# A change to a kernel

A Trainium2 kernel in Tile for eight cores. Each change is traced through the code before it is run; then its result is given, and at the end why.

## The inputs

From the reference program:

~~~python
D_MODEL = 1024
BATCH = 1
SEQ = 1024
DEPTH = 1
N_HEADS = 16
HEAD_DIM = D_MODEL // N_HEADS
D_ATTN = N_HEADS * HEAD_DIM
BLOCK_Q = 128
SB_SCALE = HEAD_DIM ** -0.5
POOL_WINDOWS = (2, 4, 8, 16)
N_POOL_GROUPS = len(POOL_WINDOWS)
D_POOL = D_MODEL
POOL_GROUP_DIM = D_POOL // N_POOL_GROUPS
SPLITS = (D_ATTN, D_ATTN, D_ATTN, D_ATTN, D_POOL, D_POOL, D_MODEL, D_MODEL)
IN_COLS = sum(SPLITS)
EPS = 1e-6
kernel_name = "hybrid_stickbreak_pool_block"
_drawn_inputs = setup_float32
def setup_float32(seed: int = 0) -> dict:
    key = jax.random.key(0)
    ks = jax.random.split(key, 13)
    f32 = jnp.float32
    nrm = lambda k, shape, s: jax.random.normal(k, shape, f32) * s
    return {
        "x": nrm(ks[0], (BATCH, SEQ, D_MODEL), 1.0),
        "c": nrm(ks[1], (BATCH, D_MODEL), 1.0),
        "norm_gain": 1.0 + nrm(ks[2], (DEPTH, D_MODEL), 0.05),
        "w_ada": nrm(ks[3], (DEPTH, D_MODEL, 3 * D_MODEL), 0.5 * D_MODEL ** -0.5),
        "b_ada": nrm(ks[4], (DEPTH, 3 * D_MODEL), 0.01),
        "w_in": nrm(ks[5], (DEPTH, D_MODEL, IN_COLS), D_MODEL ** -0.5),
        "pool_w": nrm(ks[6], (DEPTH, N_POOL_GROUPS, POOL_GROUP_DIM, POOL_GROUP_DIM), POOL_GROUP_DIM ** -0.5),
        "pool_scale": 1.0 + nrm(ks[7], (DEPTH, D_POOL), 0.1),
        "w_branch_a": nrm(ks[8], (DEPTH, D_ATTN, D_MODEL), D_ATTN ** -0.5),
        "w_branch_b": nrm(ks[9], (DEPTH, D_POOL, D_MODEL), D_POOL ** -0.5),
        "w_out": nrm(ks[10], (DEPTH, D_MODEL, D_MODEL), D_MODEL ** -0.5),
        "final_gain": 1.0 + nrm(ks[11], (D_MODEL,), 0.05),
    }
def setup_float32(seed=0):
    import zlib
    import numpy as np
    out = dict(_drawn_inputs(seed))
    spreads = {}
    factors = {'norm_gain': 5.294, 'b_ada': 8.0, 'pool_scale': 5.329}
    for name, (base, spread) in spreads.items():
        noise = np.random.default_rng([zlib.crc32(name.encode()), seed]).standard_normal(out[name].shape)
        drawn = base * np.exp(spread * noise) if base else spread * noise
        out[name] = __import__('jax').numpy.asarray(drawn.astype(out[name].dtype))
    for name, factor in factors.items():
        out[name] = (out[name] * factor).astype(out[name].dtype)
    return out
def setup_inputs():
    return {k: jnp.asarray(v).astype(jnp.bfloat16) for k, v in setup_float32(0).items()}
~~~

## The kernel

This version passes the check below.

~~~python
from contextlib import ExitStack
import ml_dtypes
import numpy as np
from concourse import bass, mybir
from concourse.libnrt import PhysicalAddress, get_dma_mask_from_physical, logical_to_physical_core_id
BF = mybir.dt.bfloat16
F32 = mybir.dt.float32
AL = mybir.AluOpType
AF = mybir.ActivationFunctionType
EPS = 1e-6
ALL = ("core_a", "core_b", "hbm")
def input_shard_spec():
    return {
        "x": (None, ALL, None),
        "w_ada": (None, None, ALL),
        "b_ada": (None, ALL),
        "pool_scale": (None, ALL),
    }
def _bands():
    out = np.zeros((4, 128, 3, 128), np.float32)
    for g, win in enumerate((2, 4, 8, 16)):
        for t in range(128):
            for tp in range(128):
                if t - win < tp <= t:
                    out[g, tp, 0, t] = 1.0 / min(t + 1, win)
                    out[g, tp, 1, t] = 1.0 / win
                if t - win < tp - 128:
                    out[g, tp, 2, t] = 1.0 / win
            out[g, t, 0, t] -= 1.0
            out[g, t, 1, t] -= 1.0
    return out.astype(ml_dtypes.bfloat16)
def _pairsum():
    p = np.arange(128)
    return ((p[:, None] % 32) == (p[None, :] % 32)).astype(np.float32)
def kernel(tc, ins, outs):
    nc = tc.nc
    x, w_in = ins["x"], ins["w_in"]
    out = outs[0]
    sp, act, dve, pe, pool_e = nc.sync, nc.scalar, nc.vector, nc.tensor, nc.gpsimd
    bands_d = nc.inline_tensor(_bands(), name="bands")
    pair_d = nc.inline_tensor(_pairsum(), name="pairs")
    def after(load, producer, why="order of the DMA queue"):
        tc.add_manual_dep(load.ins, producer.ins.name, mybir.DependencyInfo(mybir.DependencyClass.Sync, mybir.DependencyReason.DATA), reason=why)
    with ExitStack() as st:
        cp = st.enter_context(tc.sbuf_pool(name="cp", bufs=1))
        wk = st.enter_context(tc.sbuf_pool(name="wk", bufs=3))
        pa = st.enter_context(tc.psum_pool(name="pa", bufs=2))
        pt = st.enter_context(tc.psum_pool(name="pt", bufs=2))
        st_k = ExitStack()
        pkq = st_k.enter_context(tc.psum_pool(name="pkq", bufs=4))
        modg = cp.tile([128, 8, 3], F32, name="modg")
        hg = [cp.tile([128, 8, 128], BF, name=f"hg{k}") for k in range(8)]
        dT = cp.tile([128, 8, 128], BF, name="dT")
        zb_all = cp.tile([128, 8, 128], BF, name="zb_all")
        sm_all = [cp.tile([128, 8, 128], BF, name=f"sm_all{g}") for g in range(2)]
        ga_all = cp.tile([128, 8, 128], BF, name="ga_all")
        y_all = [cp.tile([128, 8, 256], BF, name=f"y_all{i}") for i in range(4)]
        cst = cp.tile([8, 128], BF, name="cst")
        vst = cp.tile([12, 128], BF, name="vst")
        xo = cp.tile([128, 1024], BF, name="xo")
        wada = cp.tile([128, 8, 384], BF, name="wada")
        W = cp.tile([128, 8, 8, 128], BF, name="W")
        bands = cp.tile([128, 3, 128], BF, name="bands")
        pairs = cp.tile([128, 128], F32, name="pairs")
        w_ba = cp.tile([128, 8, 1024], BF, name="w_ba")
        w_bb = cp.tile([128, 8, 1024], BF, name="w_bb")
        w_o = cp.tile([128, 8, 1024], BF, name="w_o")
        pw = cp.tile([128, 4, 2, 256], BF, name="pw")
        fg = cp.tile([128, 256], BF, name="fg")
        ET = mybir.EngineType
        st2 = ExitStack()
        st2.enter_context(tc.manual_schedule(engines={ET.SP, ET.Activation, ET.DVE, ET.PE, ET.Pool}))
        warm = cp.tile([128, 1], F32, name="warm")
        epst = cp.tile([128, 1], F32, name="epst")
        zt = cp.tile([128, 512], BF, name="zt")
        dve.memset(zt[:], 0.0)
        dve.memset(warm[:], 1.0)
        dve.memset(epst[:], EPS)
        cmask = cp.tile([128, 1024], BF, name="cmask")
        dve.memset(cmask[:, 0:896], 0.0)
        dve.memset(cmask[:, 896:1024], 1.0)
        act.dma_start(out=cst[:], in_=ins["c"][0].rearrange("(a b) -> a b", a=8))
        act.activation(warm[:], warm[:], AF.Sqrt)
        sp.dma_start(out=xo[:], in_=x[0])
        sp.dma_start(out=wada[:], in_=ins["w_ada"][0].rearrange("(k p) c -> p k c", p=128))
        pid = nc.sync.partition_id()
        wv = w_in[0].rearrange("(k p) (g c) -> p k g c", p=128, g=8)
        def load_w(g, k0, nk):
            src = wv[:, k0:k0 + nk, g, bass.ds(pid * 128, 128)]
            return sp.dma_start(out=W[:, k0:k0 + nk, g, :], in_=src)
        kq_loads = [[load_w(1, k, 2), load_w(0, k, 2)] for k in range(0, 8, 2)]
        for g in (2, 3, 4, 5, 7, 6):
            load_w(g, 0, 8)
        sp.dma_start(out=bands[:], in_=bands_d[bass.ds(pid // 2, 1)].rearrange("a p j t -> (a p) j t"))
        sp.dma_start(out=pw[:], in_=ins["pool_w"][0].rearrange("g (k p) d -> p g k d", p=128))
        for wt_, nm in ((w_bb, "w_branch_b"), (w_o, "w_out"), (w_ba, "w_branch_a")):
            src = ins[nm][0].rearrange("(k p) d -> p k d", p=128)
            for i in range(4):
                sp.dma_start(out=wt_[:, 2 * i:2 * i + 2], in_=src[:, 2 * i:2 * i + 2])
        sp.dma_start(out=pairs[:], in_=pair_d[:])
        for c in range(4):
            sp.dma_start(out=fg[c * 32:(c + 1) * 32, :], in_=ins["final_gain"][None, c * 256:(c + 1) * 256].to_broadcast([32, 256]))
        ident = cp.tile([128, 128], BF, name="ident")
        pool_e.memset(ident[:], 0.0)
        pool_e.affine_select(out=ident[:], in_=ident[:], compare_op=AL.not_equal, fill=1.0, base=0, pattern=[[-1, 128]], channel_multiplier=1)
        pool_e.dma_start(out=vst[0:8, :], in_=ins["norm_gain"][0].rearrange("(a b) -> a b", a=8))
        pool_e.dma_start(out=vst[8:11, :], in_=ins["b_ada"][0].rearrange("(a b) -> a b", a=3))
        pool_e.dma_start(out=vst[11:12, :], in_=ins["pool_scale"][:, :])
        pool_e.affine_select(out=cmask[:, 896:1024], in_=cmask[:, 896:1024], compare_op=AL.is_ge, fill=0.0, base=0, pattern=[[1, 128]], channel_multiplier=-1)
        NOM = 6
        oms = [cp.tile([128, 1025], F32, name=f"om{i}") for i in range(NOM)]
        for t in oms:
            pool_e.memset(t[:, 1024:1025], 1.0)
        ones = cp.tile([128, 128], BF, name="ones")
        pool_e.memset(ones[:], 1.0)
        cc = st.enter_context(tc.collective(
            replica_groups=[list(range(8))],
            shared_outs=[modg[:], *[t[:] for t in hg], dT[:], zb_all[:], *[t[:] for t in sm_all], ga_all[:], *[t[:] for t in y_all]],
            sems=23))
        S = list(cc.sems)
        sqj = wk.tile([128, 1024], BF, name="w", bufs=4)
        ssq = cp.tile([128, 2], F32, name="ssq")
        rst = cp.tile([128, 1], F32, name="rst")
        sgc = cp.tile([128, 8], F32, name="sgc")
        sc = cp.tile([128, 8], BF, name="sc")
        cT = cp.tile([128, 8], F32, name="cT")
        vT = cp.tile([128, 12], F32, name="vT")
        pwm = pkq.tile([128, 512], F32, name="k")
        def warm_up(n, w=512):
            for _ in range(n):
                pe.matmul(pwm[:, 0:w], lhsT=zt[:, 0:128], rhs=zt[:, 0:w], start=True, stop=True)
        warm_up(5)
        ptc = pa.tile([128, 8], BF, name="acc")
        pe.transpose(ptc[:], cst[:], ident[0:8, 0:8])
        act.activation(sqj[:, 0:512], xo[:, 0:512], AF.Square, accum_out=ssq[:, 0:1])
        dve.tensor_tensor_reduce(sqj[:, 512:1024], xo[:, 512:1024], xo[:, 512:1024], 1.0 / 1024, EPS, AL.mult, AL.add, ssq[:, 1:2])
        dve.tensor_copy(cT[:], ptc[:])
        act.activation(rst[:], ssq[:, 0:1], AF.Sqrt, scale=1.0 / 1024, bias=ssq[:, 1:2])
        dve.reciprocal(rst[:], rst[:])
        act.activation(sgc[:], cT[:], AF.Sigmoid)
        xn = wk.tile([128, 1024], BF, name="w", bufs=4)
        pxT0 = pt.tile([128, 2, 128], BF, name="wt")
        pxT = pt.tile([128, 6, 128], BF, name="wt")
        for sl in (slice(0, 256), slice(256, 1024)):
            dve.tensor_scalar(xn[:, sl], xo[:, sl], rst[:], None, AL.mult)
        warm_up(3)
        warm_up(2, 128)
        for k in range(8):
            pe.transpose(pxT0[:, k, :] if k < 2 else pxT[:, k - 2, :], xn[:, k * 128:(k + 1) * 128], ident[:])
        hs = [cp.tile([128, 2, 128], BF, name=f"hs{i}") for i in range(4)]
        ev = [None] * 4
        ev[0] = dve.tensor_copy(hs[0][:], pxT0[:])
        dve.tensor_tensor(sc[:], cT[:], sgc[:], AL.mult)
        ev[1] = act.copy(hs[1][:], pxT[:, 0:2, :])
        ev[2] = dve.tensor_copy(hs[2][:], pxT[:, 2:4, :])
        ev[3] = act.copy(hs[3][:], pxT[:, 4:6, :])
        ptv = pa.tile([128, 12], BF, name="acc")
        pe.transpose(ptv[:], vst[:], ident[0:12, 0:12])
        dve.tensor_copy(vT[:], ptv[:])
        pm = pa.tile([128, 3], F32, name="acc")
        for j in range(3):
            for k in range(8):
                pe.matmul(pm[:, j:j + 1], lhsT=wada[:, k, j * 128:(j + 1) * 128], rhs=sc[:, k:k + 1], start=(k == 0), stop=(k == 7))
        mods = cp.tile([128, 3], F32, name="mods")
        emod = dve.tensor_tensor(mods[:], pm[:], vT[:, 8:11], AL.add)
        def send_h(i):
            cc.remote_dma_broadcast_einops(hg[i][:], hs[i // 2][:, i % 2, :], remote_sem=S[13 + i], repeat="R p t -> S p R t")
            cc.wait_inc(S[13 + i], 16, acquire=[hg[i][:]])
        send_h(0)
        cc.remote_dma_broadcast_einops(modg[:], mods[:], remote_sem=S[0], repeat="R p f -> S p R f")
        cc.wait_inc(S[0], 16, acquire=[modg[:]])
        for i in range(1, 8):
            send_h(i)
        for i, e in ((2, emod), (3, emod)):
            for ld in kq_loads[i]:
                after(ld, e)
        mg = modg[:].rearrange("p r i -> p (r i)")
        warm_up(6)
        Am = cp.tile([128, 8], F32, name="Am")
        dve.scalar_tensor_tensor(Am[:], mg[:, 8:16], 1.0, vT[:, 0:8], AL.add, AL.mult)
        def hT(k, r0, n):
            return hg[k][:, r0:r0 + n, :]
        for k in range(8):
            dve.tensor_scalar(hT(k, 0, 8), hT(k, 0, 8), Am[:, k:k + 1], mg[:, k:k + 1], AL.mult, AL.add)
        diag = wk.tile([128, 8, 128], BF, name="wT", bufs=4)
        for k in range(8):
            pool_e.tensor_scalar(diag[:, k, :], ident[:], mg[:, 16 + k:17 + k], None, AL.mult)
        for t in y_all:
            pool_e.memset(t[:].bitcast(F32), 0.0)
        kT = [cp.tile([128, 512], BF, name=f"kT{h}") for h in range(2)]
        qT = [cp.tile([128, 512], BF, name=f"qT{h}") for h in range(2)]
        pkqs = [(p_, pkq.tile([128, 512], F32, name="k"), g, hf) for p_, g, hf in ((kT[0], 1, 0), (kT[1], 1, 1), (qT[1], 0, 1), (qT[0], 0, 0))]
        for k in range(8):
            for _, p_, g, hf in pkqs:
                pe.matmul(p_[:], lhsT=W[:, k, g, :], rhs=hT(k, 4 * hf, 4), start=(k == 0), stop=(k == 7))
        for (d, p_, g, hf), eng in zip(pkqs, (dve.tensor_copy, act.copy, dve.tensor_copy, act.copy)):
            eng(d[:], p_[:])
        st_k.close()
        st_z = ExitStack()
        pz = st_z.enter_context(tc.psum_pool(name="pz", bufs=2))
        vt = [cp.tile([128, 4, 128], BF, name=f"vt{b}") for b in range(2)]
        ut = [cp.tile([128, 4, 128], BF, name=f"ut{b}") for b in range(2)]
        sza = cp.tile([128, 1024], BF, name="sza")
        szb = cp.tile([128, 1024], BF, name="szb")
        sm = [cp.tile([128, 2, 512], BF, name=f"sm{g}") for g in range(2)]
        dTo = cp.tile([128, 1024], BF, name="dTo")
        gate = cp.tile([128, 1024], BF, name="gate")
        def tok_units(g, dst):
            for b0 in range(0, 8, 4):
                p_ = pa.tile([128, 4, 128], F32, name="acc")
                for b in range(b0, b0 + 4):
                    for k in range(8):
                        pe.matmul(p_[:, b - b0, :], lhsT=hT(k, b, 1), rhs=W[:, k, g, :], start=(k == 0), stop=(k == 7))
                    if b == b0 + 1:
                        yield
                act.copy(dst[b0 // 4][:], p_[:])
                yield
        def proj_units(g, finish):
            for hf in range(2):
                p_ = pa.tile([128, 512], F32, name="acc")
                for k in range(8):
                    pe.matmul(p_[:], lhsT=W[:, k, g, :], rhs=hT(k, 4 * hf, 4), start=(k == 0), stop=(k == 7))
                    if k == 3:
                        yield
                finish(p_, hf)
                yield
        def silu_into(dst, scale=None):
            def finish(p_, hf):
                sg = wk.tile([128, 512], F32, name="sg", bufs=2)
                act.activation(sg[:], p_[:], AF.Sigmoid)
                d = dst[:, hf * 512:(hf + 1) * 512]
                if scale is None:
                    dve.tensor_tensor(d, p_[:], sg[:], AL.mult)
                else:
                    dve.scalar_tensor_tensor(d, p_[:], scale, sg[:], AL.mult, AL.mult)
            return finish
        def sig_into(g):
            def finish(p_, hf):
                act.activation(sm[g][:, hf, :], p_[:], AF.Sigmoid)
            return finish
        def pool_units():
            for hf in range(2):
                p_ = pa.tile([128, 512], F32, name="acc")
                for i in range(4):
                    b = 4 * hf + i
                    pe.matmul(p_[:, i * 128:(i + 1) * 128], lhsT=ut[hf][:, i, :], rhs=bands[:, 0 if b == 0 else 1, :], start=True, stop=(b == 0))
                    if b:
                        pe.matmul(p_[:, i * 128:i * 128 + 16], lhsT=ut[(b - 1) // 4][:, (b - 1) % 4, :], rhs=bands[:, 2, 0:16], start=False, stop=True)
                act.copy(dTo[:, hf * 512:(hf + 1) * 512], p_[:])
            yield
        def gate_units():
            for c in range(2):
                pg = pa.tile([128, 512], F32, name="acc")
                for k in range(4):
                    pe.matmul(pg[:, k * 128:(k + 1) * 128], lhsT=ones[:], rhs=diag[:, c * 4 + k, :], start=True, stop=True)
                act.copy(gate[:, c * 512:(c + 1) * 512], pg[:])
            yield
        def a2a(dst, src, sem):
            cc.remote_dma_broadcast_einops(dst[:], src[:].rearrange("p (s t) -> p s t", s=8), remote_sem=sem, rearrange="R p S t -> S p R t")
            cc.wait_inc(sem, 16, acquire=[dst[:]])
        def all_units():
            yield from tok_units(2, vt)
            yield from proj_units(3, silu_into(sza))
            yield from tok_units(4, ut)
            zb = proj_units(5, silu_into(szb, vT[:, 11:12]))
            for _ in range(2):
                yield next(zb)
            yield from pool_units()
            yield from zb
            yield from gate_units()
            yield from proj_units(7, sig_into(1))
            yield from proj_units(6, sig_into(0))
        units = all_units()
        done = [0]
        def fill(n):
            for _ in range(n):
                next(units, None)
                done[0] += 1
        def fill_to(n):
            fill(n - done[0])
        gao = cp.tile([128, 1024], BF, name="gao")
        cnt = [0]
        ws = {}
        wTs = {}
        def front(qb):
            if qb < 0:
                return
            n = (qb + 1) * 128
            zs = [pz.tile([128, 1024], F32, name="z") for _ in range(2)]
            for kb0 in range(0, qb + 1, 4):
                m = min(4, qb + 1 - kb0) * 128
                for h in range(2):
                    hp = slice(h * 64, (h + 1) * 64)
                    pe.matmul(zs[h][:, kb0 * 128:kb0 * 128 + m], lhsT=qT[qb // 4][hp, qb % 4 * 128:(qb % 4 + 1) * 128], rhs=kT[kb0 // 4][hp, 0:m], start=True, stop=True)
            ws[qb] = []
            for h in range(2):
                om = oms[cnt[0] % NOM]
                cnt[0] += 1
                lo = 1024 - n
                act.activation(om[:, lo:1024], zs[h][:, 0:n], AF.Sigmoid, scale=-0.125)
                rv = om[:, lo:1024][:, ::-1]
                dve.tensor_tensor_scan(out=rv, data0=rv, data1=cmask[:, lo:1024][:, ::-1], initial=1.0, op0=AL.mult, op1=AL.max)
                w = wk.tile([128, 1024], BF, name="w", bufs=4)
                pool_e.tensor_tensor(w[:, 0:n], om[:, lo + 1:1025], om[:, lo:1024], AL.subtract)
                ws[qb].append(w)
        def turn(qb):
            wTs[qb] = []
            for h in range(2):
                pw_ = pt.tile([128, 8, 128], BF, name="wt")
                for kb in range(qb + 1):
                    pe.transpose(pw_[:, kb, :], ws[qb][h][:, kb * 128:(kb + 1) * 128], ident[:])
                wT = wk.tile([128, 8, 128], BF, name="wT", bufs=4)
                (act.copy if h == 0 or qb > 3 else dve.tensor_copy)(wT[:, 0:qb + 1, :], pw_[:, 0:qb + 1, :])
                wTs[qb].append(wT)
        def av(qb):
            o = pa.tile([128, 128], F32, name="acc")
            for kb in range(qb + 1):
                for h in range(2):
                    hp = slice(h * 64, (h + 1) * 64)
                    pe.matmul(o[hp, :], lhsT=vt[kb // 4][:, kb % 4, hp], rhs=wTs[qb][h][:, kb, :], start=(kb == 0), stop=(kb == qb))
            dve.tensor_tensor(gao[:, qb * 128:(qb + 1) * 128], o[:], sza[:, qb * 128:(qb + 1) * 128], AL.mult)
        fill(1)
        front(7)
        fill(3)
        front(6)
        fill(4)
        front(5)
        for qb, n1, n2 in ((7, 2, 0), (6, 2, 0), (5, 2, 0), (4, 2, 0), (3, 1, 0), (2, 1, 0), (1, 1, 0), (0, 1, 0)):
            turn(qb)
            fill(n1)
            front(qb - 3)
            av(qb)
            fill(n2)
            if qb == 3:
                a2a(dT, dTo, S[5])
            if qb == 1:
                a2a(zb_all, szb, S[6])
        a2a(ga_all, gao, S[7])
        for k in range(8):
            dve.tensor_tensor(w_o[:, k, :], w_o[:, k, :], gate[:], AL.mult)
        fill_to(22)
        a2a(sm_all[1], sm[1].rearrange("p a b -> p (a b)"), S[8])
        fill(2)
        st_z.close()
        pc = st.enter_context(tc.psum_pool(name="pc", bufs=4))
        gb = [cp.tile([128, 4, 128], BF, name=f"gb{i}") for i in range(2)]
        for i in range(2):
            pmx = pc.tile([128, 4, 128], F32, name="c")
            for m in range(4 * i, 4 * i + 4):
                for kk in range(2):
                    pe.matmul(pmx[:, m - 4 * i, :], lhsT=pw[:, m // 2, kk, (m % 2) * 128:(m % 2 + 1) * 128], rhs=dT[:, (m // 2) * 2 + kk, :], start=(kk == 0), stop=(kk == 1))
            dve.tensor_tensor(gb[i][:], pmx[:], zb_all[:, 4 * i:4 * i + 4], AL.mult)
        fill(20)
        a2a(sm_all[0], sm[0].rearrange("p a b -> p (a b)"), S[12])
        act.activation(warm[:], warm[:], AF.Sqrt)
        parts = [slice(0, 96), slice(96, 128)]
        pbs = [cp.tile([128, 4, 128], F32, name=f"pbs{i}") for i in range(2)]
        mrg = [[cp.tile([128, 4, p_.stop - p_.start], BF, name=f"mrg{h}{i}") for i in range(2)] for h, p_ in enumerate(parts)]
        def branch_b(i):
            ps = pc.tile([128, 4, 128], F32, name="c")
            for m in range(4 * i, 4 * i + 4):
                for k in range(8):
                    pe.matmul(ps[:, m - 4 * i, :], lhsT=w_bb[:, k, m * 128:(m + 1) * 128], rhs=gb[k // 4][:, k % 4, :], start=(k == 0), stop=(k == 7))
            dve.tensor_tensor(pbs[i][:], ps[:], sm_all[1][:, 4 * i:4 * i + 4], AL.mult)
        def branch_a(h, i):
            ts_ = parts[h]
            n = ts_.stop - ts_.start
            ms = slice(4 * i, 4 * i + 4)
            ps = pc.tile([128, 4, n], F32, name="c")
            for m in range(4 * i, 4 * i + 4):
                for k in range(8):
                    pe.matmul(ps[:, m - 4 * i, :], lhsT=w_ba[:, k, m * 128:(m + 1) * 128], rhs=ga_all[:, k, ts_], start=(k == 0), stop=(k == 7))
            mt = wk.tile([128, 4, 96], F32, name="mt", bufs=2)
            dve.tensor_tensor(mt[:, :, 0:n], ps[:], sm_all[0][:, ms, ts_], AL.mult)
            dve.tensor_tensor(mrg[h][i][:], mt[:, :, 0:n], pbs[i][:, :, ts_], AL.add)
        py = {}
        def project(j, ks):
            t0 = 32 * j
            if j not in py:
                py[j] = (pa if j < 2 else pc).tile([128, 256], F32, name="acc" if j < 2 else "c")
                for c in range(4):
                    pe.matmul(py[j][c * 32:(c + 1) * 32, :], lhsT=ident[:, t0:t0 + 32], rhs=xo[:, c * 256:(c + 1) * 256], start=True, stop=False)
            m0 = t0 % 96
            for k in ks:
                for c in range(4):
                    pe.matmul(py[j][c * 32:(c + 1) * 32, :], lhsT=mrg[j // 3][k // 4][:, k % 4, m0:m0 + 32], rhs=w_o[:, k, c * 256:(c + 1) * 256], start=False, stop=(k == 7))
        ysum = [cp.tile([128, 1], F32, name=f"ysum{j}") for j in range(4)]
        def square(j):
            ysq = wk.tile([128, 256], BF, name="ysq", bufs=2)
            act.activation(ysq[:], py[j][:], AF.Square, accum_out=ysum[j][:])
        def finish(j):
            pss = pt.tile([128, 1], F32, name="wt")
            pe.matmul(pss[:], lhsT=pairs[:], rhs=ysum[j][:], start=True, stop=True)
            rs = wk.tile([128, 1], F32, name="rs", bufs=2)
            act.activation(rs[:], pss[:], AF.Sqrt, scale=1.0 / 1024, bias=epst[:])
            dve.reciprocal(rs[:], rs[:])
            dve.scalar_tensor_tensor(y_all[j][:, 0, :], py[j][:], rs[:], fg[:], AL.mult, AL.mult)
        sends = [(0, 0, 128, S[9]), (1, 0, 128, S[10]), (2, 0, 128, S[11]), (3, 0, 64, S[21]), (3, 64, 128, S[22])]
        def gather():
            for arm in tc.SwitchCoreId([ET.Pool]):
                rank = arm.logical % 8
                root = logical_to_physical_core_id(arm.logical - rank, arm.node_id_4)
                to = PhysicalAddress.from_phys(root, node_id=arm.node_id_4)
                assert to.rid == arm.pa.rid
                for j, p0, p1, sem in sends:
                    if rank:
                        cc.remote_dma(y_all[j][p0:p1, rank, :], y_all[j][p0:p1, 0, :], remote_sem=sem, pid=to.pnc, routing_id=to.rid, dma_engine_mask=get_dma_mask_from_physical(arm.pa.phys, root))
                    else:
                        peers = [logical_to_physical_core_id(arm.logical + r, arm.node_id_4) for r in range(1, 8)]
                        cc.wait_inc(sem, sum(get_dma_mask_from_physical(p, root).bit_count() for p in peers), acquire=[y_all[j][p0:p1, 1:8]])
        branch_b(0)
        branch_b(1)
        branch_a(0, 0)
        branch_a(0, 1)
        project(0, range(4))
        branch_a(1, 0)
        project(0, range(4, 8))
        square(0)
        project(1, range(8))
        square(1)
        finish(0)
        branch_a(1, 1)
        finish(1)
        project(2, range(8))
        square(2)
        project(3, range(8))
        finish(2)
        square(3)
        finish(3)
        gather()
        ov = out[0].rearrange("(r t) d -> t r d", t=128)
        for j in range(4):
            for c in range(4):
                sp.dma_start(out=ov[32 * j:32 * j + 32, :, c * 256:(c + 1) * 256], in_=y_all[j][c * 32:(c + 1) * 32])
        st2.close()
~~~

## The check

Each version is built for the chip and then run in the instruction-level simulator with its race detector on. The run must end, and the outputs must be finite and agree with the reference within bounds. A version can fail by a data race, a semaphore race, a deadlock, NaN or inf, wrong values, a read of memory that it has not written, or a refusal by the build. The simulator fills memory that was never written with NaN and refuses most reads of bytes that still belong to an earlier tile. Tile gives a tile its slot at its first write; tiles of one tag take their slots in the order in which the code first writes them, while other ready work may be reordered; a deadlock over slots is found when the kernel is built.

## Change 1, to the kernel above

~~~diff
--- before.py
+++ after.py
@@ -72,12 +72,12 @@
         st2.enter_context(tc.manual_schedule(engines={ET.SP, ET.Activation, ET.DVE, ET.PE, ET.Pool}))
         warm = cp.tile([128, 1], F32, name="warm")
         epst = cp.tile([128, 1], F32, name="epst")
-        zt = cp.tile([128, 512], BF, name="zt")
-        dve.memset(zt[:], 0.0)
+        cmask = cp.tile([128, 1024], BF, name="cmask")
+        dve.memset(cmask[:, 0:512], 0.0)
+        zt = cmask
         dve.memset(warm[:], 1.0)
         dve.memset(epst[:], EPS)
-        cmask = cp.tile([128, 1024], BF, name="cmask")
-        dve.memset(cmask[:, 0:896], 0.0)
+        dve.memset(cmask[:, 512:896], 0.0)
         dve.memset(cmask[:, 896:1024], 1.0)
         act.dma_start(out=cst[:], in_=ins["c"][0].rearrange("(a b) -> a b", a=8))
         act.activation(warm[:], warm[:], AF.Sqrt)
@@ -118,7 +118,7 @@
             shared_outs=[modg[:], *[t[:] for t in hg], dT[:], zb_all[:], *[t[:] for t in sm_all], ga_all[:], *[t[:] for t in y_all]],
             sems=23))
         S = list(cc.sems)
-        sqj = wk.tile([128, 1024], BF, name="w", bufs=4)
+        sqj = wk.tile([128, 1024], BF, name="w", bufs=6)
         ssq = cp.tile([128, 2], F32, name="ssq")
         rst = cp.tile([128, 1], F32, name="rst")
         sgc = cp.tile([128, 8], F32, name="sgc")
@@ -138,7 +138,7 @@
         act.activation(rst[:], ssq[:, 0:1], AF.Sqrt, scale=1.0 / 1024, bias=ssq[:, 1:2])
         dve.reciprocal(rst[:], rst[:])
         act.activation(sgc[:], cT[:], AF.Sigmoid)
-        xn = wk.tile([128, 1024], BF, name="w", bufs=4)
+        xn = wk.tile([128, 1024], BF, name="w", bufs=6)
         pxT0 = pt.tile([128, 2, 128], BF, name="wt")
         pxT = pt.tile([128, 6, 128], BF, name="wt")
         for sl in (slice(0, 256), slice(256, 1024)):
@@ -175,7 +175,7 @@
             for ld in kq_loads[i]:
                 after(ld, e)
         mg = modg[:].rearrange("p r i -> p (r i)")
-        warm_up(6)
+        warm_up(7)
         Am = cp.tile([128, 8], F32, name="Am")
         dve.scalar_tensor_tensor(Am[:], mg[:, 8:16], 1.0, vT[:, 0:8], AL.add, AL.mult)
         def hT(k, r0, n):
@@ -205,56 +205,77 @@
         sm = [cp.tile([128, 2, 512], BF, name=f"sm{g}") for g in range(2)]
         dTo = cp.tile([128, 1024], BF, name="dTo")
         gate = cp.tile([128, 1024], BF, name="gate")
+        T = {"pe": 0.0, "act": 1.3, "dve": 1.5, "pool": 0.0}
+        def on(eng, dur, ready=0.0):
+            T[eng] = max(T[eng], ready) + dur
+            return T[eng]
+        acc_free = [0.0, 0.0]
+        def acc_tile(shape):
+            acc_free.sort()
+            T["pe"] = max(T["pe"], acc_free.pop(0))
+            return pa.tile(shape, F32, name="acc")
         def tok_units(g, dst):
             for b0 in range(0, 8, 4):
-                p_ = pa.tile([128, 4, 128], F32, name="acc")
+                p_ = acc_tile([128, 4, 128])
                 for b in range(b0, b0 + 4):
                     for k in range(8):
                         pe.matmul(p_[:, b - b0, :], lhsT=hT(k, b, 1), rhs=W[:, k, g, :], start=(k == 0), stop=(k == 7))
-                    if b == b0 + 1:
+                    if b % 2:
+                        on("pe", 1.08)
+                        if b == b0 + 3:
+                            act.copy(dst[b0 // 4][:], p_[:])
+                            acc_free.append(on("act", 0.5, T["pe"] + 0.15))
                         yield
-                act.copy(dst[b0 // 4][:], p_[:])
-                yield
         def proj_units(g, finish):
             for hf in range(2):
-                p_ = pa.tile([128, 512], F32, name="acc")
+                p_ = acc_tile([128, 512])
                 for k in range(8):
                     pe.matmul(p_[:], lhsT=W[:, k, g, :], rhs=hT(k, 4 * hf, 4), start=(k == 0), stop=(k == 7))
-                    if k == 3:
+                    if k % 4 == 3:
+                        on("pe", 1.08)
+                        if k == 7:
+                            finish(p_, hf)
                         yield
-                finish(p_, hf)
-                yield
         def silu_into(dst, scale=None):
             def finish(p_, hf):
-                sg = wk.tile([128, 512], F32, name="sg", bufs=2)
+                sg = wk.tile([128, 512], BF, name="sg", bufs=2)
+                zc = wk.tile([128, 512], BF, name="zc", bufs=2)
                 act.activation(sg[:], p_[:], AF.Sigmoid)
-                d = dst[:, hf * 512:(hf + 1) * 512]
                 if scale is None:
-                    dve.tensor_tensor(d, p_[:], sg[:], AL.mult)
+                    act.copy(zc[:], p_[:])
                 else:
-                    dve.scalar_tensor_tensor(d, p_[:], scale, sg[:], AL.mult, AL.mult)
+                    act.activation(zc[:], p_[:], AF.Copy, scale=scale)
+                acc_free.append(on("act", 1.0, T["pe"] + 0.15))
+                pump()
+                dve.tensor_tensor(dst[:, hf * 512:(hf + 1) * 512], zc[:], sg[:], AL.mult)
+                on("dve", 0.35, T["act"] + 0.1)
             return finish
         def sig_into(g):
             def finish(p_, hf):
                 act.activation(sm[g][:, hf, :], p_[:], AF.Sigmoid)
+                acc_free.append(on("act", 0.5, T["pe"] + 0.15))
             return finish
         def pool_units():
             for hf in range(2):
-                p_ = pa.tile([128, 512], F32, name="acc")
+                p_ = acc_tile([128, 512])
                 for i in range(4):
                     b = 4 * hf + i
                     pe.matmul(p_[:, i * 128:(i + 1) * 128], lhsT=ut[hf][:, i, :], rhs=bands[:, 0 if b == 0 else 1, :], start=True, stop=(b == 0))
                     if b:
                         pe.matmul(p_[:, i * 128:i * 128 + 16], lhsT=ut[(b - 1) // 4][:, (b - 1) % 4, :], rhs=bands[:, 2, 0:16], start=False, stop=True)
+                on("pe", 0.4)
                 act.copy(dTo[:, hf * 512:(hf + 1) * 512], p_[:])
-            yield
+                acc_free.append(on("act", 0.5, T["pe"] + 0.15))
+                yield
         def gate_units():
             for c in range(2):
-                pg = pa.tile([128, 512], F32, name="acc")
+                pg = acc_tile([128, 512])
                 for k in range(4):
                     pe.matmul(pg[:, k * 128:(k + 1) * 128], lhsT=ones[:], rhs=diag[:, c * 4 + k, :], start=True, stop=True)
+                on("pe", 0.3)
                 act.copy(gate[:, c * 512:(c + 1) * 512], pg[:])
-            yield
+                acc_free.append(on("act", 0.5, T["pe"] + 0.15))
+                yield
         def a2a(dst, src, sem):
             cc.remote_dma_broadcast_einops(dst[:], src[:].rearrange("p (s t) -> p s t", s=8), remote_sem=sem, rearrange="R p S t -> S p R t")
             cc.wait_inc(sem, 16, acquire=[dst[:]])
@@ -265,80 +286,119 @@
             zb = proj_units(5, silu_into(szb, vT[:, 11:12]))
             for _ in range(2):
                 yield next(zb)
-            yield from pool_units()
-            yield from zb
+            pool = pool_units()
+            yield next(pool)
+            yield next(zb)
+            yield next(pool)
+            yield next(zb)
             yield from gate_units()
             yield from proj_units(7, sig_into(1))
             yield from proj_units(6, sig_into(0))
         units = all_units()
+        n_units = 4 * 6 + 2 + 2
         done = [0]
+        dT_at, zb_at, mb_at = 15, 17, 23
         def fill(n):
             for _ in range(n):
-                next(units, None)
+                next(units)
                 done[0] += 1
-        def fill_to(n):
-            fill(n - done[0])
         gao = cp.tile([128, 1024], BF, name="gao")
-        cnt = [0]
-        ws = {}
-        wTs = {}
+        order = [7, 6, 5, 4, 3, 2, 1, 0]
+        scans, ws, wTs = [], {}, {}
+        z_free, sub_done, wT_done, turned = [0.0, 0.0], {}, {}, set()
         def front(qb):
-            if qb < 0:
-                return
             n = (qb + 1) * 128
+            T["pe"] = max([T["pe"], *z_free])
             zs = [pz.tile([128, 1024], F32, name="z") for _ in range(2)]
             for kb0 in range(0, qb + 1, 4):
                 m = min(4, qb + 1 - kb0) * 128
                 for h in range(2):
                     hp = slice(h * 64, (h + 1) * 64)
                     pe.matmul(zs[h][:, kb0 * 128:kb0 * 128 + m], lhsT=qT[qb // 4][hp, qb % 4 * 128:(qb % 4 + 1) * 128], rhs=kT[kb0 // 4][hp, 0:m], start=True, stop=True)
-            ws[qb] = []
+            on("pe", 0.11 + n * 0.00052)
             for h in range(2):
-                om = oms[cnt[0] % NOM]
-                cnt[0] += 1
+                om = oms[(order.index(qb) * 2 + h) % NOM]
                 lo = 1024 - n
                 act.activation(om[:, lo:1024], zs[h][:, 0:n], AF.Sigmoid, scale=-0.125)
-                rv = om[:, lo:1024][:, ::-1]
-                dve.tensor_tensor_scan(out=rv, data0=rv, data1=cmask[:, lo:1024][:, ::-1], initial=1.0, op0=AL.mult, op1=AL.max)
-                w = wk.tile([128, 1024], BF, name="w", bufs=4)
-                pool_e.tensor_tensor(w[:, 0:n], om[:, lo + 1:1025], om[:, lo:1024], AL.subtract)
-                ws[qb].append(w)
+                z_free[h] = on("act", 0.06 + n * 0.00084, T["pe"] + 0.15)
+                scans.append((qb, h, om, lo, T["act"] + 0.1))
+            ws[qb] = []
+        def scan():
+            qb, h, om, lo, ready = scans.pop(0)
+            n = 1024 - lo
+            rv = om[:, lo:1024][:, ::-1]
+            dve.tensor_tensor_scan(out=rv, data0=rv, data1=cmask[:, lo:1024][:, ::-1], initial=1.0, op0=AL.mult, op1=AL.max)
+            on("dve", 0.06 + n * 0.00208, ready)
+            w = wk.tile([128, 1024], BF, name="w", bufs=6)
+            pool_e.tensor_tensor(w[:, 0:n], om[:, lo + 1:1025], om[:, lo:1024], AL.subtract)
+            sub_done[qb, h] = on("pool", 0.06 + n * 0.00219, T["dve"] + 0.15)
+            ws[qb].append(w)
+        def room(qb):
+            return len([1 for q, h in sub_done if h == 1 and q not in turned]) < 3 or qb in [q for q, h in sub_done]
+        def pump():
+            while scans and room(scans[0][0]) and max(T["dve"], scans[0][4]) <= T["pe"]:
+                scan()
         def turn(qb):
             wTs[qb] = []
             for h in range(2):
                 pw_ = pt.tile([128, 8, 128], BF, name="wt")
                 for kb in range(qb + 1):
                     pe.transpose(pw_[:, kb, :], ws[qb][h][:, kb * 128:(kb + 1) * 128], ident[:])
+                on("pe", (qb + 1) * 0.068)
                 wT = wk.tile([128, 8, 128], BF, name="wT", bufs=4)
-                (act.copy if h == 0 or qb > 3 else dve.tensor_copy)(wT[:, 0:qb + 1, :], pw_[:, 0:qb + 1, :])
+                n = (qb + 1) * 128
+                if T["dve"] + 0.5 < T["act"] and not scans:
+                    dve.tensor_copy(wT[:, 0:qb + 1, :], pw_[:, 0:qb + 1, :])
+                    wT_done[qb] = max(wT_done.get(qb, 0), on("dve", 0.06 + n * 0.0006, T["pe"] + 0.15))
+                else:
+                    act.copy(wT[:, 0:qb + 1, :], pw_[:, 0:qb + 1, :])
+                    wT_done[qb] = max(wT_done.get(qb, 0), on("act", 0.06 + n * 0.00084, T["pe"] + 0.15))
                 wTs[qb].append(wT)
+            turned.add(qb)
         def av(qb):
-            o = pa.tile([128, 128], F32, name="acc")
+            o = acc_tile([128, 128])
             for kb in range(qb + 1):
                 for h in range(2):
                     hp = slice(h * 64, (h + 1) * 64)
                     pe.matmul(o[hp, :], lhsT=vt[kb // 4][:, kb % 4, hp], rhs=wTs[qb][h][:, kb, :], start=(kb == 0), stop=(kb == qb))
+            on("pe", 0.1 + (qb + 1) * 0.068)
+            pump()
             dve.tensor_tensor(gao[:, qb * 128:(qb + 1) * 128], o[:], sza[:, qb * 128:(qb + 1) * 128], AL.mult)
+            acc_free.append(on("dve", 0.25, T["pe"] + 0.15))
+        sent = set()
+        def send_ready(force=False):
+            for at, dst, src, sem in ((dT_at, dT, dTo, S[5]), (zb_at, zb_all, szb, S[6])):
+                if sem not in sent and (done[0] >= at + 2 or force):
+                    sent.add(sem)
+                    a2a(dst, src, sem)
         fill(1)
         front(7)
-        fill(3)
-        front(6)
-        fill(4)
-        front(5)
-        for qb, n1, n2 in ((7, 2, 0), (6, 2, 0), (5, 2, 0), (4, 2, 0), (3, 1, 0), (2, 1, 0), (1, 1, 0), (0, 1, 0)):
-            turn(qb)
-            fill(n1)
-            front(qb - 3)
-            av(qb)
-            fill(n2)
-            if qb == 3:
-                a2a(dT, dTo, S[5])
-            if qb == 1:
-                a2a(zb_all, szb, S[6])
+        fronts, turns, avs = order[1:], list(order), []
+        while turns or avs:
+            pump()
+            send_ready()
+            now = T["pe"]
+            if avs and wT_done[avs[0]] + 0.1 <= now:
+                av(avs.pop(0))
+            elif turns and sub_done.get((turns[0], 1), 1e9) + 0.1 <= now and len(avs) < 2:
+                turn(turns[0])
+                avs.append(turns.pop(0))
+            elif fronts and max(z_free) <= now and (len(order) - len(fronts) < 3 or (order[len(order) - len(fronts) - 3], 1) in sub_done):
+                front(fronts.pop(0))
+            elif done[0] < n_units - 4:
+                fill(1)
+            else:
+                later = [wT_done[avs[0]] + 0.1] if avs else []
+                if turns and len(avs) < 2:
+                    if (turns[0], 1) not in sub_done:
+                        scan()
+                    later.append(sub_done.get((turns[0], 1), now) + 0.1)
+                T["pe"] = max(now, min(later)) + 0.01
+        send_ready(True)
         a2a(ga_all, gao, S[7])
         for k in range(8):
             dve.tensor_tensor(w_o[:, k, :], w_o[:, k, :], gate[:], AL.mult)
-        fill_to(22)
+        fill(n_units - 4 - done[0])
         a2a(sm_all[1], sm[1].rearrange("p a b -> p (a b)"), S[8])
         fill(2)
         st_z.close()
@@ -350,7 +410,7 @@
                 for kk in range(2):
                     pe.matmul(pmx[:, m - 4 * i, :], lhsT=pw[:, m // 2, kk, (m % 2) * 128:(m % 2 + 1) * 128], rhs=dT[:, (m // 2) * 2 + kk, :], start=(kk == 0), stop=(kk == 1))
             dve.tensor_tensor(gb[i][:], pmx[:], zb_all[:, 4 * i:4 * i + 4], AL.mult)
-        fill(20)
+        fill(2)
         a2a(sm_all[0], sm[0].rearrange("p a b -> p (a b)"), S[12])
         act.activation(warm[:], warm[:], AF.Sqrt)
         parts = [slice(0, 96), slice(96, 128)]
@@ -423,8 +483,9 @@
         finish(1)
         project(2, range(8))
         square(2)
-        project(3, range(8))
+        project(3, range(4))
         finish(2)
+        project(3, range(4, 8))
         square(3)
         finish(3)
         gather()
~~~

### Trace

1. The hunks, in order.
- a. `zt` becomes an alias of `cmask`; the zero memset is split into 0:512 and 512:896.
- b. Tag `w` goes from 4 to 6 slots (`sqj`, `xn`, `w`).
- c. `warm_up(7)`: one more matmul into `pwm`.
- d. A build-time clock `T`, and `acc_tile` over `pa` tag `acc` (2 slots). Evacuations stay before the last yield.
- e. `silu_into`: `sg` becomes bf16, new tag `zc`, ScalarE `Copy` with `scale=vT[:, 11:12]`.
- f. Pool and gate units yield per half; `n_units` = 28; `next(units)` loses its default.
- g. Scans are deferred into `scans`; `om` is indexed by position; `turn` picks its engine by clock.
- h. A while loop orders av, turn, front and fill; `send_ready` sends `dT` (S[5]) and `zb_all` (S[6]).
- i. Tail fills 24−done, 2, 2; `project(3)` is split round `finish(2)`.

2. Hunks a, c. `warm_up` reads `zt[:, 0:128]` and `zt[:, 0:512]`, all written by the first memset. The `affine_select` touches only 896:1024. `pwm` is never read.

3. Hunks b, e, SBUF per partition, in bytes. In `cp`: hg 16384, five exchanged tiles 10240, y_all 16384, xo 2048, wada 6144, W 16384, three weights 49152, pw 4096, oms about 24800, cmask 2048, kT/qT 4096, vt/ut 4096, sza/szb/dTo/gate/gao 10240, sm 4096, hs 2048, gb/pbs/mrg 8192, small tiles about 3000: about 179 KiB. In `wk`: w 12288, wT 8192, sg and zc 4096, mt 3072, ysq 1024: 28 KiB, plus rs. The total is near 207.5 KiB against about 208. The growth is w +4096, zt −1024, sg −2048, zc +2048: +3072. Small tiles, padded to 32 bytes: modg 96, cst 256, vst 256, bands 768, pairs 512, fg 512, ident 256, ones 256, cT/vT/sgc/sc/ssq/rst/mods/Am/warm/epst 352, four ysum 128: 3392. Six oms of 4128 give 24768. `cp` = 16384+10240+16384+2048+6144+16384+49152+4096+24768+2048+4096+4096+10240+4096+2048+8192+3392 = 183808. `wk` = 28672+64 = 28736. The sum is 212544 against about 212,800, so about 250 bytes remain. It fits, narrowly; the Trainium skill's page "SBUF — State Buffer" gives the usable size only as approximately 208 KiB.

4. Hunk e, operands. Both ScalarE instructions read PSUM and write bf16 to SBUF. The Trainium skill's page "ScalarE: Activation LUTs" allows scale as a per-partition pointer; `vT` is fp32, written by `dve.tensor_copy(vT[:], ptv[:])` early. Another skill page notes special operand handling for Copy without giving it, so this operand rests on the general statement. The value scale·z·sigmoid(z) is unchanged apart from two bf16 roundings into a bf16 result.

5. Hunk f, counts. Units: vt 1–4, sza 5–8, ut 9–12, zb 13–14, pool 15, zb 16, pool 17, zb 18, gate 19–20, sm[1] 21–24, sm[0] 25–28. That is 28 `next` calls for 28 yields. `dTo` is complete at 17 = 15+2; `szb` at 18, sent at 19. `gate` and `sm[1]`: the tail order depends on `done`, settled in step 9. During unit 15 the zb second half is not yet allocated; unit 16 opens it, 17 takes the other `acc` slot and frees it, 18 closes it. An open unit plus an av needs two slots, so `acc_free.pop(0)` never finds an empty list.

6. The loop by clock; is `vt` or `sza` read before it is written? `av(7)` needs units 4 and 8.
- fill 1: pe 1.08. front(7): pe 1.72, z_free 2.79, 3.71.
- units 2, 3: pe 3.88 (act 4.21). Scan 7.0: dve 5.08, pool 7.53.
- front(6): pe 4.46, z_free 5.42, 6.23. Unit 4: pe 5.54, act 6.73. Scan 7.1: dve 7.27, sub_done 9.84.
- unit 5: pe 6.62. front(5): pe 7.13, act 8.69.
- unit 6: pe 8.21, act 9.69; scan 6.0 (dve 9.19, pool 11.86), `sza` first half, dve 10.14.
- unit 7: pe 9.29. 9.94 > 9.29, so no turn; front(4) needs (7,1), present, and z_free 8.69: it issues, pe 9.73, act about 11.08.
- unit 8: pe 10.81, act 12.08; scan 6.1 (dve 12.07, pool 14.24), `sza` second half.
- turn(7) follows, then av(7) later. Both tiles are complete by then.

7. `om` reuse. front(4), position 3, writes oms 0 and 1, last used by block 7. Its guard is `(order[...-3], 1) in sub_done`: with k fronts issued it asks that block k−3 has both scans and subtracts emitted, and those are the previous users of slots (2k+h)%6. For k=7, block 0 takes oms 2, 3 after block 3. The scan covers only `lo:1024`, freshly written; column 1024 stays 1.0.

8. Slots; can a wait close a cycle?
- `w`: `room` lets a new block start only with fewer than three finished unturned blocks, so at most six live tiles. `turned.add` comes after the transposes are emitted, so a reused slot's readers precede it on PE. The forced `scan()` runs only when `turns[0]` is unfinished; scans are FIFO in the order of `turns`, so it is that block's and nothing else is live. Could `scans` be empty there? That needs `turns[0]` unfronted with fills exhausted. The previous block's turn follows its subtract, well after its z_free, and the guard holds, so the front branch is taken first.
- `wT`: `len(avs) < 2` bounds live tiles to four; `diag` is a further holder until unit 20. Allocation order is diag, 7.0, 7.1, 6.0, 6.1. With diag holding one slot, three remain. If turn(6) is emitted before av(7), copy 6.1 waits for av(7), which on PE comes after the transposes of 6; these need `pt` slots freed by earlier copies only. turn(7) ends at pe 11.90, wT_done about 13.9; turn(6) needs 14.34; av is tested first with 14.0, so av(7) precedes it. In the worse case of two turned blocks, copy x.1 stalls ScalarE until the older av finishes. That av needs its own earlier copies and an `acc` slot, released by evacuations. With `sub_done` spaced about 3–4 apart and `wT_done` about 2 after a turn, av(q) is emitted before turn(q−1) while diag lives; the 20 units end near pe 28, when the small blocks begin.
- `pz`: each front waits on sigmoids already emitted. `sg`, `zc`: freed by the multiply in the same finish; scans pumped before it wait only on earlier instructions.

9. Hunks h, i. PE work is about 23 for 24 units plus about 12 for attention, while Pool's subtracts end near 7.5+19; fill is taken whenever nothing is ready, so done exceeds 19 before the loop ends, and the forced send finds nothing incomplete. The `w_o` multiply precedes `fill(24−done)` and needs unit 20. At loop end pe is about 30 or more, with attention 12 and fronts included, which leaves at least 18 of fill time; units 1–20 cost 16×1.08+1.4 = 18.7. Counting by clock, the chain scan, subtract, turn, copy, av for the last blocks leaves gaps that fills take, so 20 is likely reached but was not run to the end. Semaphores each get one send through `sent`.

10. `project(3, range(4))` opens `py[3]` with `start=True`; `finish(2)` writes `pss` in a `pt` bank, so the written-bits of `py[3]` survive and `stop` falls on k=7.

11. Weighing. No fault is certain. Open margins are about 250 bytes of SBUF, the pointer scale on Copy, and the clock-dependent position of gate units against `w_o`. The riskiest new access is the `om` rewrite, closed by the `in sub_done` guard. The forecast is a pass.

Verdict before the run: it passes the check (chance of passing: 66 in 100).

### Result

The version deadlocked.

~~~text
concourse.bass_interp.DeadlockException: Deadlock detected!
Tile wT_891 (needed by I-892, InstTensorCopy from kernel.py::354) is waiting for a slot of tag 'wT' (without tag= or offset=, a tile's tag is its name) of pool 'wk' (bufs=4); all of that tag's slots are held by wT_327, wT_870, wT_875, wT_887.
Tile acc_905 (needed by I-906, InstMatmult from kernel.py::363) is waiting for a slot of tag 'acc' (without tag= or offset=, a tile's tag is its name) of pool 'pa' (bufs=2); all of that tag's slots are held by acc_846, acc_893.
If the tiles on a line above must be live at the same time, raise bufs= for their tag or give some of them another tag.
Core 0, ins I-902, InstTensorCopy from kernel.py::267 deadlocked waiting for instruction I-892, InstTensorCopy from kernel.py::354 to start in instruction I-902
Core 0, ins I-903, InstRemoteDMABroadcastHostgenTriggerAnt from kernel.py::280 deadlocked waiting for instruction I-902, InstTensorCopy from kernel.py::267 to complete in instruction I-903
Core 0, ins I-904, InstRemoteWaitInc from kernel.py::281 deadlocked waiting for instruction I-903, InstRemoteDMABroadcastHostgenTriggerAnt from kernel.py::280 to complete in instruction I-904
Core 0, ins I-907, InstMatmult from kernel.py::363 deadlocked waiting for instruction I-906, InstMatmult from kernel.py::363 to start in instruction I-907
Core 0, ins I-908, InstMatmult from kernel.py::363 deadlocked waiting for instruction I-907, InstMatmult from kernel.py::363 to start in instruction I-908
Core 0, ins I-910, InstTensorTensor from kernel.py::366 deadlocked waiting for instruction I-908, InstMatmult from kernel.py::363 to complete in instruction I-910
Core 0, ins I-910, InstTensorTensor from kernel.py::366 deadlocked wai
~~~

## Trying a fix

I-892, the ScalarE copy in `turn`, wants wT_891 while four tiles hold the tag. Counting allocations gives, likely: wT_327 is `diag`, wT_870 and wT_875 are block 1, wT_887 is 0.0 and wT_891 is 0.1. Block 1's slots need av(1), I-906 to I-908, which needs acc_905. acc_846 is likely the open second half of zb (unit 16); acc_893 is pool unit 17, whose evacuation I-902 queues behind I-892. Cycle. `len(avs) < 2` ignores `diag`, live until unit 20. While it lives, only one turned block may await av; another 2048-byte slot exceeds step 3's margin. The same run shows only 17 units filled before av(1): the loop does not guarantee `szb` or `gate` before their uses, so units through 20 must precede them. The message's last line is cut.

~~~diff
--- before.py
+++ after.py
@@ -381,5 +381,5 @@
             if avs and wT_done[avs[0]] + 0.1 <= now:
                 av(avs.pop(0))
-            elif turns and sub_done.get((turns[0], 1), 1e9) + 0.1 <= now and len(avs) < 2:
+            elif turns and sub_done.get((turns[0], 1), 1e9) + 0.1 <= now and len(avs) < (1 if done[0] < 20 else 2):
                 turn(turns[0])
                 avs.append(turns.pop(0))
@@ -395,4 +395,5 @@
                     later.append(sub_done.get((turns[0], 1), now) + 0.1)
                 T["pe"] = max(now, min(later)) + 0.01
+        fill(20 - done[0])
         send_ready(True)
         a2a(ga_all, gao, S[7])
~~~

With `diag` live, a turn now starts only after the previous av is emitted, so every `wT` wait points to earlier instructions; after unit 20 four tiles fit four slots. A refused turn falls through to front or fill, and the idle branch needs 24 units, where the limit is 2 again. The added fill completes `szb` and `gate`, and is empty when 20 are done. The later tail remains an untested risk; a pass is likely. Chance of passing: 83 in 100.

The patched version passed the check.

The run confirms that the two edits together pass; it was not a run on a chip. It does not show that the added `fill` was needed: the 17 units are read from the order of ids, not stated by the message. The patch cures the fault. It gives up, until unit 20, transposing the next block while an `av` is pending. Another place, not run, is `all_units`: `gate_units` moved to its front, with `dT_at` and `zb_at` raised by 2. The loop would still not guarantee `szb`, so the added `fill` would stay.

One range in the try is short: by the code `av(1)` has four matmuls, I-906 to I-909, and I-910 is its multiply.

## Why change 1 failed

The rule comes from the message and the code: a tile's first write needs a free slot of its tag, and under `manual_schedule` a blocked instruction holds those behind it on its engine. So whatever must run to free the slot may not wait on that engine's later work. The original kernel also keeps `diag` in tag `wT`; its fixed order put each `av` before the next `turn`, so 1+2 tiles were enough.

On a chip. The build stops while the instructions are being ordered, so no program exists and nothing reaches a chip.

The trace in hindsight. Step 8 saw `diag` as a further holder and the stall of "copy x.1", then dismissed it: "av(q) is emitted before turn(q−1) while diag lives; the 20 units end near pe 28, when the small blocks begin". That is false: the ids fit two transposes between wT_870 and wT_875 and one between wT_887 and wT_891, so `turn(0)` came before `av(1)`, and I-902 is the copy of unit 17, so `diag` was still live. The clock was run by hand only as far as `av(7)` against `turn(6)`. The subtract cost `n * 0.00219` shrinks with the block, so late turns bunch up.

Step 8 also took the `acc` slot as "released by evacuations" without noting that these can queue behind the stalled copy on ScalarE. Step 5 already had both slots taken across units 16 and 17.

Step 9's "done exceeds 19 before the loop ends" is likely false for the failing version, and "20 is likely reached" with it: only `av(0)` is left after `av(1)`. If only 17 units were done at the loop's end, the forced send, which "finds nothing incomplete" in step 9, would send `szb` before unit 18 writes its second half; with fewer than 20, the `w_o` multiply would read `gate` before all of it is written. No run showed either. In the patched version `fill(20 - done[0])` stands before both uses.

To carry over. When a fixed emission order becomes clock-driven, count for each tag the most tiles the guards admit, including long-lived tiles that borrow the tag. If that exceeds `bufs`, follow the stalled write's engine queue to see what it holds back, releases of other slots included, and whether the wanted slot's release depends on any of it.
